# A change to a kernel

A Trainium2 kernel in Tile for eight cores. Each change is traced through the code before it is run; then its result is given, and at the end why.

## The inputs

From the reference program:

~~~python
D_MODEL = 1024
BATCH = 1
SEQ = 256
DEPTH = 2
CHUNK = 64
Q_BLOCK = 128
ROPE_THETA = 10000.0
RMS_EPS = 1e-6
D_FF = 2816
DA_HEADS = 4
DA_HEAD_DIM = 64
DA_V_DIM = 2 * DA_HEAD_DIM
DA_WIDTH = DA_HEADS * DA_V_DIM
ML_HEADS = 4
ML_QK_DIM = 64
ML_V_DIM = 128
ML_WIDTH = ML_HEADS * ML_V_DIM
ML_CONV = 4
ML_QK_COLS = 2 * ML_HEADS * ML_QK_DIM
MIX_WIDTH = DA_WIDTH + ML_WIDTH
COLS = (DA_HEADS * 2 * DA_HEAD_DIM, DA_HEADS * 2 * DA_HEAD_DIM, DA_WIDTH,
        ML_QK_COLS, ML_WIDTH, ML_WIDTH, 2 * ML_HEADS)
SPLIT_IDX = tuple(int(s) for s in np.cumsum(COLS)[:-1])
IN_COLS = int(sum(COLS))
kernel_name = 'hybrid_diffattn_mlstm_macaron'
_drawn_inputs = setup_float32
def setup_float32(seed: int = 0) -> dict:
    key = jax.random.key(0)
    ks = jax.random.split(key, 13)
    f32 = jnp.float32
    x = jax.random.normal(ks[0], (BATCH, SEQ, D_MODEL), f32)
    ffn_w_in = jax.random.normal(ks[1], (DEPTH, 2, D_MODEL, 2 * D_FF), f32) * D_MODEL ** -0.5
    ffn_w_out = jax.random.normal(ks[2], (DEPTH, 2, D_FF, D_MODEL), f32) * D_FF ** -0.5
    norm_gains = 1.0 + 0.05 * jax.random.normal(ks[3], (DEPTH, 6, D_MODEL), f32)
    mix_w_in = jax.random.normal(ks[4], (DEPTH, D_MODEL, IN_COLS), f32) * D_MODEL ** -0.5
    mix_w_out = jax.random.normal(ks[5], (DEPTH, MIX_WIDTH, D_MODEL), f32) * MIX_WIDTH ** -0.5
    da_lambda = 0.1 * jax.random.normal(ks[6], (DEPTH, 4, DA_HEAD_DIM), f32)
    da_subln_g = 1.0 + 0.05 * jax.random.normal(ks[7], (DEPTH, DA_V_DIM), f32)
    ml_conv_w = jax.random.normal(ks[8], (DEPTH, ML_CONV, ML_QK_COLS), f32) * ML_CONV ** -0.5
    ml_conv_b = 0.01 * jax.random.normal(ks[9], (DEPTH, ML_QK_COLS), f32)
    ml_gate_b = jnp.concatenate([
        0.1 * jax.random.normal(ks[10], (DEPTH, ML_HEADS), f32),
        jax.random.uniform(ks[11], (DEPTH, ML_HEADS), f32, minval=3.0, maxval=6.0)], axis=-1)
    ml_norm_g = 1.0 + 0.05 * jax.random.normal(ks[12], (DEPTH, ML_V_DIM), f32)
    return {'x': x, 'ffn_w_in': ffn_w_in, 'ffn_w_out': ffn_w_out, 'norm_gains': norm_gains,
            'mix_w_in': mix_w_in, 'mix_w_out': mix_w_out, 'da_lambda': da_lambda,
            'da_subln_g': da_subln_g, 'ml_conv_w': ml_conv_w, 'ml_conv_b': ml_conv_b,
            'ml_gate_b': ml_gate_b, 'ml_norm_g': ml_norm_g}
def setup_float32(seed=0):
    import zlib
    import numpy as np
    out = dict(_drawn_inputs(seed))
    spreads = {}
    factors = {'ml_conv_b': 7.249}
    for name, (base, spread) in spreads.items():
        noise = np.random.default_rng([zlib.crc32(name.encode()), seed]).standard_normal(out[name].shape)
        drawn = base * np.exp(spread * noise) if base else spread * noise
        out[name] = __import__('jax').numpy.asarray(drawn.astype(out[name].dtype))
    for name, factor in factors.items():
        out[name] = (out[name] * factor).astype(out[name].dtype)
    return out
def setup_inputs():
    return {k: jnp.asarray(v).astype(jnp.bfloat16) for k, v in setup_float32(0).items()}
~~~

## The kernel

This version passes the check below.

~~~python
import math
import ml_dtypes
import numpy as np
import concourse.bass as bass
from concourse import mybir
BF = mybir.dt.bfloat16
F32 = mybir.dt.float32
AF = mybir.ActivationFunctionType
OP = mybir.AluOpType
AX = mybir.AxisListType
GROUPS = [list(range(8))]
NEG = -1e30
EPS = 1e-6
D, FF, SH = 1024, 2816, 352
HID = [(0, 128), (128, 128), (256, 96)]
class Driver:
    HOP = 120
    def __init__(self, filler):
        self.filler = filler
        self.log = []
        self.free, self.events, self.threads, self.n = {}, {}, [], 0
    def add(self, gen, ready=0, prio=0):
        self.n += 1
        t = dict(gen=gen, ready=ready, prio=prio, n=self.n, op=None, val=None)
        self.threads.append(t)
        self._next(t)
    def _next(self, t):
        while True:
            try:
                op = t["gen"].send(None)
            except StopIteration:
                self.threads.remove(t)
                return
            if op[0] == "T":
                t["ready"] += op[1]
            elif op[0] == "at":
                t["ready"] = max(t["ready"], op[1])
            elif op[0] == "set":
                self.events[op[1]] = t["ready"]
            elif op[0] == "go":
                self.add(op[1], t["ready"], t["prio"] + op[2])
            else:
                t["op"] = op
                return
    def run(self):
        while self.threads:
            best = None
            for t in self.threads:
                op = t["op"]
                if op[0] == "wait":
                    if op[1] not in self.events:
                        continue
                    key = (max(t["ready"], self.events[op[1]]), -1, 0, t["n"])
                else:
                    key = (max(t["ready"], self.free.get(op[0], 0)), op[2] if len(op) > 2 else t["prio"], t["ready"], t["n"])
                if best is None or key < best[0]:
                    best = (key, t)
            assert best is not None, "threads wait for each other"
            t, op = best[1], best[1]["op"]
            start = best[0][0]
            if op[0] == "wait":
                t["ready"] = start
            else:
                gap = start - self.free.get(op[0], 600)
                if op[0] == "P" and gap > 250:
                    self.filler(int(gap / 107))
                self.free[op[0]] = start + op[1]
                if op[0] == "X":
                    self.log.append(start)
                t["ready"] = start + op[1] + self.HOP
            self._next(t)
def input_shard_spec():
    return {}
def _tables():
    bf = ml_dtypes.bfloat16
    p = np.arange(128)
    ident = np.eye(128, dtype=np.float32)
    mean = np.full((128, 128), 1.0 / 1024, np.float32)
    causal = np.where(p[:, None] <= p[None, :], 0.0, NEG).astype(np.float32)
    one = np.ones((128, 128), np.float32)
    rot = np.zeros((128, 128), np.float32)
    rot[p ^ 32, p] = 1.0
    cb = np.concatenate([ident, mean, causal, one, rot], 1).astype(bf)
    inv = 10000.0 ** (-np.arange(0, 64, 2, dtype=np.float32) / 64)
    ang = np.arange(256, dtype=np.float32)[None, :] * inv[:, None].astype(np.float32)
    c, s = np.cos(ang), np.sin(ang)
    cos = np.concatenate([c, c], 0)
    sin = np.concatenate([-s, s], 0)
    rope = np.stack([np.concatenate([cos * 0.125, cos], 0), np.concatenate([sin * 0.125, sin], 0)], 1)
    km = np.zeros((64, 2, 256), np.float32)
    for st in range(2):
        km[st, 0, st * 128:st * 128 + 64] = 1.0
        km[st, 1, st * 128 + 64:st * 128 + 128] = NEG
    sel = np.zeros((8, 2), np.float32)
    sel[:4, 0] = 1.0
    sel[4:, 1] = -1.0
    return cb, rope.astype(np.float32), km.astype(bf), sel
def kernel(tc, ins, outs):
    nc = tc.nc
    x, out = ins["x"], outs[0]
    cb_np, rope_np, km_np, sel_np = _tables()
    cb_d = nc.inline_tensor(cb_np, "tab_cb")
    rope_d = nc.inline_tensor(rope_np, "tab_rope")
    km_d = nc.inline_tensor(km_np, "tab_km")
    sel_d = nc.inline_tensor(sel_np, "tab_sel")
    pid = nc.sync.partition_id()
    head, mp = pid % 4, pid // 4
    gpid = nc.gpsimd.partition_id()
    ghead = gpid % 4
    with (
        tc.sbuf_pool(name="keep", bufs=1) as keep,
        tc.sbuf_pool(name="ffw", bufs=2) as ffw,
        tc.sbuf_pool(name="work", bufs=2) as work,
        tc.sbuf_pool(name="one", bufs=1) as one,
        tc.psum_pool(name="ps", bufs=7) as psp,
        tc.psum_pool(name="fill", bufs=1) as fillp,
        tc.manual_schedule(engines={mybir.EngineType.PE, mybir.EngineType.Activation, mybir.EngineType.DVE,
                                    mybir.EngineType.Pool}),
    ):
        cnt = [0]
        def K(shape, dt, name):
            return keep.tile(shape, dt, name=name)
        def W(shape, dt, tag):
            cnt[0] += 1
            return work.tile(shape, dt, name=f"{tag}_{cnt[0]}", tag=tag)
        def W1(shape, dt, tag):
            cnt[0] += 1
            return one.tile(shape, dt, name=f"{tag}_{cnt[0]}", tag=tag)
        def P(s, shape, dt=F32):
            cnt[0] += 1
            return psp.tile(shape, dt, name=f"ps{s}_{cnt[0]}", tag="ps")
        zero = keep.tile([128, 128], BF, name="zero")
        nc.vector.memset(zero[:], 0.0)
        idle = fillp.tile([128, 512], F32, name="idle")
        def filler(n):
            for _ in range(n):
                nc.tensor.matmul(idle[:, 0:128], lhsT=zero[:], rhs=zero[:], start=True, stop=True)
        V, S, G, T = nc.vector, nc.scalar, nc.gpsimd, nc.tensor
        gdma = nc.gpsimd.dma_start
        issued = []
        def dma(out, in_, window=720):
            kb = math.prod(out.shape) * (4 if out.dtype == F32 else 2) / 1024
            if out.shape[-1] < 256:
                kb *= 2
            ins = nc.sync.dma_start(out=out, in_=in_).ins
            tot = kb
            for prev, size in reversed(issued):
                tot += size
                if tot > window:
                    tc.add_manual_dep(ins, prev.name, mybir.DependencyInfo(
                        mybir.DependencyClass.Sync, mybir.DependencyReason.DATA), reason="loads in flight")
                    break
            issued.append((ins, kb))
        epsc = K([128, 2], F32, "epsc")
        V.memset(epsc[:, 0:1], EPS)
        V.memset(epsc[:, 1:2], math.log(EPS))
        nc.scalar.preload_act_table_set("natural_log_exp_and_others")
        xs = [K([128, D], BF, f"xs{s}") for s in range(2)]
        xo = K([32, D], BF, "xo")
        cb = K([128, 640], BF, "cb")
        dma(xs[0][:], x[0, 0:128, :], 4000)
        nc.scalar.dma_start(out=cb[:], in_=cb_d[:, :])
        gr = K([100, 128], BF, "gr")
        nc.scalar.dma_start(out=gr[0:96, :], in_=ins["norm_gains"].rearrange("l i (k d) -> (l i k) d", d=128))
        gdma(out=gr[96:98, :], in_=ins["da_subln_g"][:, :])
        gdma(out=gr[98:100, :], in_=ins["ml_norm_g"][:, :])
        ident, mean, causal, oneb, rot = (cb[:, i * 128:(i + 1) * 128] for i in range(5))
        wg, wu, wo, wt, wn, wmo = {}, {}, {}, {}, {}, {}
        def load_ffn_in(l, f, part=range(4), window=720):
            for h in part:
                for nm, dst, off in (("g", wg, 0), ("u", wu, FF)):
                    t = ffw.tile([128, 2, SH], BF, name=f"w{nm}{l}{f}{h}", tag=f"w{nm}{h}")
                    dst[l, f, h] = t
                    src = ins["ffn_w_in"][l, f, h * 256:(h + 1) * 256, bass.ds(pid * SH + off, SH)]
                    dma(t[:], src.rearrange("(k p) c -> p k c", p=128), window)
        def load_ffn_out(l, f, window=720):
            for i, (o, n) in enumerate(HID):
                t = ffw.tile([128, D], BF, name=f"wo{l}{f}{i}", tag=f"wo{i}")
                wo[l, f, i] = t
                dma(t[0:n, :], ins["ffn_w_out"][l, f, bass.ds(pid * SH + o, n), :], window)
        def load_mix_in(l):
            w = ins["mix_w_in"][l]
            t = K([128, 8, 256], BF, f"wt{l}")
            n = K([128, 8, 384], BF, f"wn{l}")
            wt[l], wn[l] = t, n
            def ld(dst, c0, width, parts):
                m = 8 // parts
                for i in range(parts):
                    dma(dst[:, i * m:(i + 1) * m, :],
                        w[i * m * 128:(i + 1) * m * 128, bass.ds(c0, width)].rearrange("(k p) c -> p k c", p=128))
            ld(t[:, :, 128:192], head * 64 + 1536, 64, 1)
            ld(t[:, :, 192:256], head * 64 + 1792, 64, 1)
            ld(t[:, :, 0:64], head * 128 + mp * 64, 64, 1)
            ld(t[:, :, 64:128], head * 128 + mp * 64 + 512, 64, 1)
            ld(n[:, :, 0:128], head * 128 + 1024, 128, 2)
            ld(n[:, :, 128:256], head * 128 + 2048, 128, 2)
            ld(n[:, :, 256:384], head * 128 + 2560, 128, 2)
        def load_mix_out(l):
            for k in (4, 5, 6, 7, 0, 1, 2, 3):
                t = K([128, D], BF, f"wm{l}{k}")
                wmo[l, k] = t
                dma(t[:], ins["mix_w_out"][l, k * 128:(k + 1) * 128, :])
        load_ffn_in(0, 0, (0, 1), 4000)
        dma(xs[1][:], x[0, 128:256, :], 4000)
        load_ffn_in(0, 0, (2, 3), 4000)
        load_ffn_out(0, 0, 4000)
        for s in range(2):
            dma(xo[s * 16:(s + 1) * 16, :], x[0, bass.ds(pid * 16 + s * 128, 16), :], 4000)
        rope = K([128, 2, 256], F32, "rope")
        selc = K([128, 2], F32, "selc")
        gdma(out=selc[:], in_=sel_d[bass.ds(gpid, 1), :].partition_broadcast(128))
        lamb, cwt, cbr, gbx, wgx, qx, kx = [], [], [], [], [], [], []
        onef = K([1, 128], F32, "onef")
        V.memset(onef[:], 1.0)
        ulhs = K([1, 256], F32, "ulhs")
        def small_loads(l, put, hd):
            wgx.append(K([128, 8, 33], BF, f"wgx{l}"))
            gbx.append(K([1, 33], BF, f"gbx{l}"))
            V.memset(wgx[l][:], 0.0)
            V.memset(gbx[l][:], 0.0)
            for g, c in ((0, 32), (1, 0)):
                put(out=wgx[l][:, :, c:c + 1],
                    in_=ins["mix_w_in"][l][:, bass.ds(hd + 3072 + g * 4, 1)].rearrange("(k p) c -> p k c", p=128))
                put(out=gbx[l][:, c:c + 1], in_=ins["ml_gate_b"][l:l + 1, bass.ds(hd + g * 4, 1)])
            a, b = K([128, 256], BF, f"qx{l}"), K([128, 256], BF, f"kx{l}")
            put(out=a[64:128, :], in_=km_d[:, 0, :])
            put(out=b[64:128, :], in_=km_d[:, 1, :])
            qx.append(a)
            kx.append(b)
            t = K([128, 4], BF, f"cw{l}")
            for g in range(2):
                put(out=t[g * 64:(g + 1) * 64, :],
                    in_=ins["ml_conv_w"][l, :, bass.ds(hd * 64 + g * 256, 64)].rearrange("j c -> c j"))
            cwt.append(t)
            t = K([1, 2, 64], BF, f"cbr{l}")
            for g in range(2):
                put(out=t[:, g, :], in_=ins["ml_conv_b"][l:l + 1, bass.ds(hd * 64 + g * 256, 64)])
            cbr.append(t)
            t = K([128, 4, 64], BF, f"lam{l}")
            put(out=t[:], in_=ins["da_lambda"][l:l + 1].partition_broadcast(128))
            lamb.append(t)
        small_loads(0, gdma, ghead)
        small_loads(1, gdma, ghead)
        load_mix_in(0)
        dma(rope[:], rope_d[:, :, :])
        load_mix_out(0)
        load_ffn_in(0, 1)
        load_ffn_out(0, 1)
        load_ffn_in(1, 0)
        load_ffn_out(1, 0)
        load_mix_in(1)
        load_mix_out(1)
        load_ffn_in(1, 1)
        load_ffn_out(1, 1)
        MM = 64
        gT = K([128, 100], F32, "gT")
        gH = K([128, 96], F32, "gH")
        res = [None, None]
        flip = [0, 0]
        def gain(l, i, t=gT):
            c = (l * 6 + i) * 8
            return t[:, c:c + 8]
        def bc(g, n):
            return g.unsqueeze(2).broadcast_to([128, 8, n])
        def r16(ap):
            return ap.rearrange("p (r t) -> p r t", t=16)
        def k16(ap):
            return ap.rearrange("p (k t) -> p k t", t=16)
        def rsqrt(src, shape, scale, tag):
            ln = W(shape, F32, tag + "l")
            yield "A", 100
            S.activation(ln[:], src, AF.Ln, scale=scale, bias=epsc[:, 0:1])
            r = W(shape, F32, tag + "r")
            yield "A", 100
            S.activation(r[:], ln[:], AF.Exp, scale=-0.5)
            return r
        def start_consts():
            yield "P", 200
            gp = P(0, [128, 100], BF)
            T.transpose(gp[:], gr[:], ident[0:100, 0:100])
            yield "D", 150
            V.tensor_copy(gT[:], gp[:])
            yield "D", 150
            V.tensor_scalar(gH[:], gT[:, 0:96], 0.5, None, OP.mult)
            yield ("set", "gains")
        def warm_up():
            yield ("at", 6500)
            yield "P", 0
        def own_residual():
            yield ("at", 13500)
            yield "P", 300
            op = P(1, [128, 8, 32], BF)
            for k in range(8):
                T.transpose(op[:, k, :], xo[:, k * 128:(k + 1) * 128], ident[0:32, 0:32])
            for s in range(2):
                t = W([128, 8, 16], F32, f"res{s}")
                yield "D", 200
                V.tensor_copy(t[:], op[:, :, s * 16:(s + 1) * 16])
                res[s] = t
        def first_norm(s):
            sq = W1([128, D], BF, f"part{s}")
            ss = W([128, 1], F32, "fss")
            yield "A", 1050
            S.activation(sq[:], xs[s][:], AF.Square, accum_out=ss[:])
            r = yield from rsqrt(ss[:], [128, 1], 1.0 / 1024, f"f{s}")
            xn = W([128, D], BF, f"rv{s}")
            yield "D", 600
            V.tensor_scalar(xn[:], xs[s][:], r[:], None, OP.mult)
            h = W([128, 8, 8, 16], BF, f"hT{s}")
            g = gain(0, 0)
            yield ("wait", "gains")
            for q in range(2):
                yield "P", 450
                tp = P(s, [128, 4, 128], BF)
                for k in range(4):
                    T.transpose(tp[:, k, :], xn[:, (q * 4 + k) * 128:(q * 4 + k + 1) * 128], ident)
                yield "D", 600
                V.tensor_tensor(h[:, :, q * 4:q * 4 + 4, :].rearrange("p r k t -> p k r t"),
                                tp[:].rearrange("p k (r t) -> p k r t", t=16),
                                g[:, q * 4:q * 4 + 4].unsqueeze(2).unsqueeze(3).broadcast_to([128, 4, 8, 16]), OP.mult)
            return h
        def exchange(dst, src, s, ns, **pat):
            yield "T", 380
            yield "X", ns
            with tc.collective(replica_groups=GROUPS, shared_outs=[dst], sems=1, stream=f"st{s}") as cc:
                (recv,) = cc.sems
                inc = cc.remote_dma_broadcast_einops(dst, src, remote_sem=recv, **pat)
                cc.wait_inc(recv, inc, acquire=[dst])
            yield "T", 100
        def mm4(n):
            return n * MM
        def ffn(l, f, s, h):
            hid = []
            if (l, f, s) == (0, 0, 0):
                gus = [[P(s, [128, 128]) for _ in range(2)] for _ in HID]
                for q in range(4):
                    for i, (o, n) in enumerate(HID):
                        yield "P", 4 * MM
                        for j, wsrc in enumerate((wg, wu)):
                            for k in range(q * 2, q * 2 + 2):
                                T.matmul(r16(gus[i][j][0:n, :]), lhsT=wsrc[l, f, q][:, k % 2, o:o + n], rhs=h[:, :, k, :],
                                         start=k == 0, stop=k == 7)
                        if q == 3:
                            hd = W([128, 128], BF, f"hd{s}{i}")
                            hid.append(hd)
                            yield ("go", silu_mul(gus[i][0][:], gus[i][1][:], hd, n, (l, f, s, i)), -1)
            for i, (o, n) in enumerate(() if hid else HID):
                gu = P(s, [128, 2, 128])
                for j, wsrc in enumerate((wg, wu)):
                    for kk in range(2):
                        yield "P", 4 * MM
                        for k in range(kk * 4, kk * 4 + 4):
                            T.matmul(r16(gu[0:n, j, :]), lhsT=wsrc[l, f, k // 2][:, k % 2, o:o + n], rhs=h[:, :, k, :],
                                     start=k == 0, stop=k == 7)
                hd = W([128, 128], BF, f"hd{s}{i}")
                hid.append(hd)
                yield ("go", silu_mul(gu[:, 0, :], gu[:, 1, :], hd, n, (l, f, s, i)), -1)
            part = W1([128, 8, 8, 16], BF, f"part{s}")
            dps = [P(s, [128, 4, 128]) for _ in range(2)]
            for i, (o, n) in enumerate(HID):
                yield ("wait", (l, f, s, i))
                for q in range(2):
                    yield "P", 4 * MM, -3 + s
                    for dd in range(4):
                        d = q * 4 + dd
                        T.matmul(dps[q][:, dd, :], lhsT=wo[l, f, i][0:n, d * 128:(d + 1) * 128], rhs=hid[i][0:n, :],
                                 start=i == 0 and dd == 0, stop=i == 2 and dd == 3)
                    if i == 2:
                        yield ("go", evac(part, dps[q], q * 2, (l, f, s, "e", q * 2)), -1)
                        yield ("go", evac(part, dps[q], q * 2 + 1, (l, f, s, "e", q * 2 + 1)), -1)
            for q in range(4):
                yield ("wait", (l, f, s, "e", q))
            rv = W([128, 8, 128], BF, f"rv{s}")
            yield from exchange(rv[:], part[:].rearrange("p s k t -> p s (k t)"), s, 728, rearrange="R p S f -> S p R f")
            H = P(s, [128, 128])
            for rr in range(2):
                yield "P", 4 * MM, -4
                for r in range(rr * 4, rr * 4 + 4):
                    T.matmul(H[:], lhsT=ident, rhs=rv[:, r, :], start=r == 0, stop=r == 7)
            return H
        def gate_up(gate, up, pr, n, ev):
            yield "D", 200
            V.tensor_copy(pr[0:n, :], up[0:n, :])
            yield "D", 200
            V.tensor_tensor(pr[0:n, :], gate[0:n, :], pr[0:n, :], OP.mult)
        def silu_mul(gate, up, hd, n, ev):
            s, i = ev[2], ev[3]
            e = W([128, 128], F32, f"se{s}")
            pr = W([128, 128], F32, f"sg{s}")
            yield ("go", gate_up(gate, up, pr, n, ev), 0)
            yield "A", 160
            S.activation(e[0:n, :], gate[0:n, :], AF.Exp, scale=-1.0)
            yield "A", 180
            S.activation(e[0:n, :], e[0:n, :], AF.Ln, bias=1.0)
            yield "A", 180
            S.activation(e[0:n, :], e[0:n, :], AF.Exp, scale=-1.0)
            yield "D", 200
            V.tensor_tensor(hd[0:n, :], e[0:n, :], pr[0:n, :], OP.mult)
            yield ("set", ev)
        def evac(part, dp, q, ev):
            o_ap = part[:, :, q * 2:q * 2 + 2, :].rearrange("p s k t -> p k s t")
            i_ap = dp[:, q % 2 * 2:q % 2 * 2 + 2, :].rearrange("p k (s t) -> p k s t", t=16)
            if q % 2 == 0:
                yield "A", 270
                S.activation(o_ap, i_ap, AF.Copy)
            else:
                yield "D", 340
                V.tensor_copy(o_ap, i_ap)
            yield ("set", ev)
        def colstat(s, sq, n=16):
            yield "P", 230, -4
            ms = idle[:, 128 + s * 64 + flip[s] * 32:128 + s * 64 + flip[s] * 32 + n]
            flip[s] ^= 1
            for k in range(8):
                T.matmul(ms, lhsT=mean, rhs=sq[:, k, :], start=k == 0, stop=k == 7)
            return ms
        def hg_of(H, hg, g):
            yield "D", 200
            V.tensor_tensor(hg[:], k16(H[:]), bc(g, 16), OP.mult)
        def post(l, s, H, gi, half, nxt):
            sq = W([128, 8, 16], BF, f"psq{s}")
            yield "A", 160
            S.activation(sq[:], k16(H[:]), AF.Square)
            hg = W([128, 8, 16], F32, f"hg{s}")
            yield ("go", hg_of(H, hg, gain(l, gi, gH if half else gT)), 0)
            ms = yield from colstat(s, sq)
            rs = yield from rsqrt(ms, [128, 16], 1.0, f"n{s}")
            t = W([128, 8, 16], F32, f"pt{s}")
            yield "D", 200
            V.tensor_tensor(t[:], hg[:], rs[:].unsqueeze(1).broadcast_to([128, 8, 16]), OP.mult)
            if nxt is None:
                fo = W([128, 16, 8], BF, f"fo{s}")
                yield "D", 200
                V.tensor_tensor(fo[:].rearrange("p t k -> p k t"), t[:], res[s][:], OP.add)
                return fo
            r = W([128, 8, 16], F32, f"res{s}")
            yield "D", 200
            V.tensor_tensor(r[:], t[:], res[s][:], OP.add)
            res[s] = r
            sq2 = W([128, 8, 16], BF, f"psq2{s}")
            yield "A", 160
            S.activation(sq2[:], r[:], AF.Square)
            xg = W([128, 8, 16], F32, f"xg{s}")
            yield ("go", xg_of(r, xg, gain(*nxt)), 0)
            ms2 = yield from colstat(s, sq2)
            rs2 = yield from rsqrt(ms2, [128, 16], 1.0, f"n{s}")
            hn = W([128, 8, 16], BF, f"hn{s}")
            yield "D", 200
            V.tensor_tensor(hn[:], xg[:], rs2[:].unsqueeze(1).broadcast_to([128, 8, 16]), OP.mult)
            h = W([128, 8, 8, 16], BF, f"hT{s}")
            yield from exchange(h[:].rearrange("p r k t -> p r (k t)"), hn[:].rearrange("p k t -> p (k t)"), s, 728,
                                repeat="R p f -> S p R f")
            return h
        def xg_of(r, xg, g):
            yield "D", 200
            V.tensor_tensor(xg[:], r[:], bc(g, 16), OP.mult)
        mc = {}
        def mix_consts(l, at):
            yield ("at", at)
            yield ("wait", "gains")
            if l:
                yield ("wait", "rep1")
            lam_init = 0.8 - 0.6 * math.exp(-0.3 * l)
            pr = W([128, 2, 64], F32, "lpr")
            yield "D", 200
            V.tensor_tensor(pr[:], lamb[l][:, 0:4:2, :], lamb[l][:, 1:4:2, :], OP.mult)
            sm = W([128, 2], F32, "lsm")
            yield "D", 200
            V.tensor_reduce(sm[:], pr[:], AX.X, OP.add)
            ex = W([128, 2], F32, "lex")
            yield "A", 100
            S.activation(ex[:], sm[:], AF.Exp)
            lam = W([128, 1], F32, "llam")
            yield "D", 100
            V.tensor_tensor(lam[:], ex[:, 0:1], ex[:, 1:2], OP.subtract)
            coef = K([128, 1], F32, f"coef{l}")
            yield "D", 100
            V.tensor_scalar(lam[:], lam[:], lam_init, selc[:, 1:2], OP.add, OP.mult)
            yield "D", 100
            V.tensor_tensor(coef[:], lam[:], selc[:, 0:1], OP.add)
            cwf = K([128, 4], F32, f"cwf{l}")
            yield "D", 100
            V.tensor_copy(cwf[:], cwt[l][:])
            dj = K([128, 4, 128], BF, f"dj{l}")
            for j in range(4):
                yield "D", 130
                V.tensor_scalar(dj[:, j, :], ident, cwf[:, j:j + 1], None, OP.mult)
            gs = K([128, 1], F32, f"gs{l}")
            yield "D", 100
            V.tensor_scalar(gs[:], gT[:, 96 + l:97 + l], 1.0 - lam_init, None, OP.mult)
            xc = K([128, 3 + 256], BF, f"xc{l}")
            yield "D", 100
            V.memset(xc[:, 0:3], 0.0)
            mc[l] = dict(
                coef=coef, dj=dj, gs=gs, xc=xc, mqk=K([64, 2, 256], BF, f"mqk{l}"), mlg=gT[:, 98 + l:99 + l],
                v=K([128, 2, 256], BF, f"vv{l}"), sc=K([1, 2, 256], F32, f"scan{l}"), uc={},
            )
            yield ("set", ("mc", l))
        def mix_gate(l, s, h, ev, out):
            c = mc[l]
            tk = slice(s * 128, (s + 1) * 128)
            gp = P(s, [33, 128])
            for kk in range(2):
                yield "P", 4 * MM
                for k in range(kk * 4, kk * 4 + 4):
                    T.matmul(r16(gp[:]), lhsT=wgx[l][:, k, :], rhs=h[:, :, k, :], start=k == 0, stop=False)
            T.matmul(gp[:], lhsT=gbx[l][:], rhs=oneb[0:1, :], start=False, stop=True)
            a = W([1, 128], F32, "ga")
            yield "A", 160
            S.activation(a[:], gp[0:1, :], AF.Abs)
            ig = W([1, 128], F32, "gi")
            yield "D", 200
            V.tensor_copy(ig[:], gp[32:33, :])
            e = W([1, 128], F32, "ge")
            yield "A", 160
            S.activation(e[:], a[:], AF.Exp, scale=-1.0)
            ln = W([1, 128], F32, "gl")
            yield "A", 160
            S.activation(ln[:], e[:], AF.Ln, bias=1.0)
            lf = W([1, 128], F32, "gf")
            yield "D", 200
            V.scalar_tensor_tensor(lf[:], gp[0:1, :], 0.0, ln[:], OP.min, OP.subtract)
            sc = c["sc"]
            b0 = 0.0 if s == 0 else sc[:, 0, 127:128]
            m0 = 0.0 if s == 0 else sc[:, 1, 127:128]
            if s:
                yield ("wait", (l, 0, "scan"))
            yield "D", 350
            V.tensor_tensor_scan(sc[:, 0, tk], onef[0:1, :], lf[:], b0, OP.mult, OP.add)
            yield "D", 350
            V.tensor_tensor_scan(sc[:, 1, tk], lf[:], ig[:], m0, OP.add, OP.max)
            yield ("set", ev + ("scan",))
            yield "D", 200
            V.tensor_tensor(ulhs[0:1, tk], ig[:], sc[:, 0, tk], OP.subtract)
            nM = W([1, 128], F32, "nM")
            yield "D", 200
            V.tensor_tensor(nM[:], sc[:, 0, tk], sc[:, 1, tk], OP.subtract)
            yield ("go", mix_ucol(l, s, ev, sc[:, 1, tk], out), 0)
            yield "P", (2 * s + 1) * 270 + 70, -2
            ub = P(s, [128, s + 1, 128])
            for j in range(s + 1):
                T.matmul(ub[:, j, :], lhsT=onef[0:1, :], rhs=nM[:], start=True, stop=j < s)
            T.matmul(ub[:, s, :], lhsT=ident, rhs=causal, start=False, stop=True)
            ee = W([128, s + 1, 128], F32, f"ee{s}")
            yield ("wait", ev + ("uc",))
            yield ("wait", (l, 0, "uc"))
            for j in range(s + 1):
                yield "A", 180
                S.activation(ee[:, j, :], ub[:, j, :], AF.Exp, bias=c["uc"][j][:])
            out["ee"] = ee
            yield ("set", ev + ("ee",))
        def mix_ucol(l, s, ev, m, out):
            c = mc[l]
            yield "P", 80, -2
            up = idle[:, 384 + s:385 + s]
            T.matmul(up, lhsT=ulhs[:, s * 128:(s + 1) * 128], rhs=onef[0:1, 0:1], start=True, stop=True)
            uc = W([128, 1], F32, f"uc{s}")
            yield "A", 100
            S.activation(uc[:], up, AF.Copy)
            c["uc"][s] = uc
            yield ("set", ev + ("uc",))
            fr = W([1, 128], BF, "fr")
            yield "A", 160
            S.activation(fr[:], m, AF.Exp, scale=-2.0, bias=epsc[0:1, 1:2])
            yield "P", MM
            fl = P(s, [128, 128])
            T.matmul(fl[:], lhsT=oneb[0:1, :], rhs=fr[:], start=True, stop=True)
            out["fl"] = fl
            yield ("set", ev + ("fl",))
        def mix_o(l, s, h, ev, out):
            c = mc[l]
            hk = W1([128, 8, 128], BF, f"part{s}")
            yield "D", 340
            V.tensor_copy(hk[:].rearrange("p k (r t) -> p r k t", t=16), h[:])
            n1 = P(s, [128, 256])
            for kk in range(4):
                yield "P", 4 * MM, 2 + 4 * s
                for k in range(kk * 2, kk * 2 + 2):
                    T.matmul(n1[:], lhsT=hk[:, k, :], rhs=wn[l][:, k, 0:256], start=k == 0, stop=k == 7)
            yield "A", 270
            S.activation(c["v"][:, s, :], n1[:], AF.Copy)
            yield ("set", ev + ("v",))
            mo = P(s, [128, 128])
            for kk in range(2):
                yield "P", 4 * MM, 2 + 4 * s
                for k in range(kk * 4, kk * 4 + 4):
                    T.matmul(r16(mo[:]), lhsT=wn[l][:, k, 256:384], rhs=h[:, :, k, :], start=k == 0, stop=k == 7)
            so = W([128, 128], F32, "so")
            yield "A", 160
            S.activation(so[:], mo[:], AF.Exp, scale=-1.0)
            yield "A", 160
            S.activation(so[:], so[:], AF.Ln, bias=1.0)
            sg = W([128, 128], F32, "sg")
            yield "A", 160
            S.activation(sg[:], so[:], AF.Exp, scale=-1.0)
            out["sg"] = sg
            yield ("set", ev + ("sg",))
        def mix_ml(l, s, h, ev, out, snd):
            c = mc[l]
            nb = s + 1
            tk = slice(s * 128, (s + 1) * 128)
            p3 = P(s, [128, 128])
            for kk in range(2):
                yield "P", 4 * MM
                for k in range(kk * 4, kk * 4 + 4):
                    T.matmul(r16(p3[:]), lhsT=wt[l][:, k, 128:256], rhs=h[:, :, k, :], start=k == 0, stop=k == 7)
            xc = c["xc"]
            yield "A", 160
            S.activation(xc[:, 3 + s * 128:3 + (s + 1) * 128], p3[:], AF.Copy)
            yield ("set", ev + ("xc",))
            yield ("wait", (l, 0, "xc"))
            cv = P(s, [64, 2, 128])
            yield "P", 10 * MM
            for g in range(2):
                for j in range(4):
                    T.matmul(cv[:, g, :], lhsT=c["dj"][:, j, g * 64:(g + 1) * 64], rhs=xc[:, s * 128 + j:s * 128 + j + 128],
                             start=j == 0, stop=False)
                T.matmul(cv[:, g, :], lhsT=cbr[l][0:1, g, :], rhs=oneb[0:1, :], start=False, stop=True)
            ce = W([64, 2, 128], F32, "ce")
            yield "A", 270
            S.activation(ce[:], cv[:], AF.Exp, scale=-1.0)
            yield "A", 270
            S.activation(ce[:], ce[:], AF.Ln, bias=1.0)
            cr = W([64, 2, 128], F32, "cr")
            yield "A", 270
            S.activation(cr[:], ce[:], AF.Exp, scale=-1.0)
            mqk = c["mqk"]
            yield "D", 340
            V.tensor_tensor(mqk[:, :, tk], cr[:], cv[:], OP.mult)
            yield ("set", ev + ("mqk",))
            yield ("wait", (l, 0, "mqk"))
            yield "P", nb * MM
            sm = P(s, [128, nb, 128])
            for j in range(nb):
                T.matmul(sm[:, j, :], lhsT=mqk[:, 1, j * 128:(j + 1) * 128], rhs=mqk[:, 0, tk], start=True, stop=True)
            yield ("wait", ev + ("ee",))
            ww = W([128, nb, 128], BF, f"ww{s}")
            yield "D", 200 * nb
            V.scalar_tensor_tensor(ww[:], sm[:], 0.125, out["ee"][:], OP.mult, OP.mult)
            yield ("wait", ev + ("v",))
            yield ("wait", (l, 0, "v"))
            yield "P", 2 * nb * MM
            nd = P(s, [128, 2, 128])
            for j in range(nb):
                T.matmul(nd[:, 0, :], lhsT=c["v"][:, j, 128:256], rhs=ww[:, j, :], start=j == 0, stop=j == s)
            for j in range(nb):
                T.matmul(nd[:, 1, :], lhsT=oneb, rhs=ww[:, j, :], start=j == 0, stop=j == s)
            sq = W([128, 128], BF, "zsq")
            yield "A", 160
            S.activation(sq[:], nd[:, 0, :], AF.Square)
            d2 = W([128, 128], F32, "zd2")
            yield "A", 160
            S.activation(d2[:], nd[:, 1, :], AF.Square)
            yield ("wait", ev + ("fl",))
            yield ("wait", ev + ("sg",))
            yield "P", MM
            ms = P(s, [128, 128])
            T.matmul(ms[:], lhsT=mean, rhs=sq[:], start=True, stop=True)
            yield "D", 200
            V.scalar_tensor_tensor(d2[:], d2[:], EPS, out["fl"][:], OP.mult, OP.max)
            yield "D", 200
            V.scalar_tensor_tensor(d2[:], ms[:], 8.0, d2[:], OP.mult, OP.add)
            yield "A", 160
            S.activation(d2[:], d2[:], AF.Ln)
            za = W([128, 128], F32, "za")
            yield "D", 200
            V.scalar_tensor_tensor(za[:], nd[:, 0, :], c["mlg"], out["sg"][:], OP.mult, OP.mult)
            yield "A", 160
            S.activation(d2[:], d2[:], AF.Exp, scale=-0.5)
            yield "D", 200
            V.tensor_tensor(snd[:, :, 1, :], r16(za[:]), r16(d2[:]), OP.mult)
            yield ("set", ev + ("ml",))
        def rope_cos(t1, p1, tk):
            yield "D", 200
            V.tensor_tensor(t1[:], p1[:], rope[:, 0, tk], OP.mult)
        def mix_da(l, s, h, ev, snd):
            c = mc[l]
            nb = s + 1
            nk = nb * 128
            tk = slice(s * 128, (s + 1) * 128)
            p1 = P(s, [128, 128])
            for kk in range(2):
                yield "P", 4 * MM
                for k in range(kk * 4, kk * 4 + 4):
                    T.matmul(r16(p1[:]), lhsT=wt[l][:, k, 0:128], rhs=h[:, :, k, :], start=k == 0, stop=k == 7)
            pb = W([128, 128], BF, f"pb{s}")
            yield "A", 160
            S.activation(pb[:], p1[:], AF.Copy)
            t1 = W([128, 128], F32, "rt1")
            yield ("go", rope_cos(t1, p1, tk), 0)
            yield "P", MM
            p2 = P(s, [128, 128])
            T.matmul(p2[:], lhsT=rot, rhs=pb[:], start=True, stop=True)
            t2 = W([128, 128], F32, "rt2")
            yield "D", 200
            V.tensor_tensor(t2[:], p2[:], rope[:, 1, tk], OP.mult)
            yield "D", 200
            V.tensor_tensor(qx[l][0:64, tk], t1[0:64, :], t2[0:64, :], OP.add)
            yield "D", 200
            V.tensor_tensor(kx[l][0:64, tk], t1[64:128, :], t2[64:128, :], OP.add)
            yield ("set", ev + ("kx",))
            yield ("wait", (l, 0, "kx"))
            yield "P", nb * MM
            sd = P(s, [128, nk])
            T.matmul(sd[:], lhsT=qx[l][:, tk], rhs=kx[l][:, 0:nk], start=True, stop=True)
            nm = W([128, 1], F32, "nm")
            yield "D", 200 * nb
            V.tensor_reduce(nm[:], sd[:], AX.X, OP.max, negate=True)
            pe = W([128, nk], BF, f"pe{s}")
            sl = W([128, 1], F32, "sl")
            yield "A", 100 + 160 * nb
            S.activation(pe[:], sd[:], AF.Exp, bias=nm[:], accum_out=sl[:])
            rl = W([128, 1], F32, "rl")
            yield "D", 80
            V.reciprocal(rl[:], sl[:])
            dg = W([128, 128], BF, "dg")
            yield "D", 200
            V.tensor_scalar(dg[:], ident, rl[:], c["coef"][:], OP.mult, OP.mult)
            yield "P", nb * MM
            tpd = P(s, [128, nb, 128])
            for j in range(nb):
                T.matmul(tpd[:, j, :], lhsT=pe[:, j * 128:(j + 1) * 128], rhs=dg[:], start=True, stop=True)
            pT = W([128, nb, 128], BF, f"pT{s}")
            yield "A", 30 + 130 * nb
            S.activation(pT[:], tpd[:], AF.Copy)
            yield ("wait", ev + ("v",))
            yield ("wait", (l, 0, "v"))
            yield "P", nb * MM
            oT = P(s, [128, 128])
            for j in range(nb):
                T.matmul(oT[:], lhsT=c["v"][:, j, 0:128], rhs=pT[:, j, :], start=j == 0, stop=j == s)
            yield "A", 160
            S.activation(snd[:, :, 0, :], r16(oT[:]), AF.Copy)
            yield ("set", ev + ("da",))
        def mixer(l, s, h):
            c = mc[l]
            ev = (l, s)
            out = {}
            snd = W([128, 8, 2, 16], BF, f"snd{s}")
            yield ("go", mix_gate(l, s, h, ev, out), 0)
            yield ("go", mix_ml(l, s, h, ev, out, snd), 0)
            yield ("go", mix_da(l, s, h, ev, snd), 0)
            yield ("go", mix_o(l, s, h, ev, out), 0)
            yield ("wait", ev + ("ml",))
            yield ("wait", ev + ("da",))
            yield ("set", ev + ("snd",))
            rc = W([128, 8, 2, 16], BF, f"rc{s}")
            yield from exchange(rc[:].rearrange("p r a t -> p r (a t)"), snd[:].rearrange("p r a t -> p r (a t)"), s, 182,
                                rearrange="R p S f -> S p R f")
            o = W([128, 4, 16], F32, f"oo{s}")
            yield "D", 140
            V.tensor_tensor(o[:], rc[:, 0:4, 0, :], rc[:, 4:8, 0, :], OP.add)
            osq = W([128, 4, 16], BF, f"osq{s}")
            yield "A", 130
            S.activation(osq[:], o[:], AF.Square)
            H = P(s, [128, 128])
            om = idle[:, 256 + s * 64:320 + s * 64]
            yield "P", 50
            T.matmul(om, lhsT=mean, rhs=osq[:].rearrange("p n t -> p (n t)"), start=True, stop=True)
            ors = yield from rsqrt(om, [128, 64], 8.0, f"o{s}")
            yy = W([128, 4, 16], BF, f"yy{s}")
            yield "D", 200
            V.scalar_tensor_tensor(yy[:], o[:], c["gs"][:], ors[:].rearrange("p (n t) -> p n t", t=16), OP.mult, OP.mult)
            for d in range(8):
                if d % 4 == 0:
                    yield "P", 880
                for kk in range(8):
                    k = (kk + 4) % 8
                    rhs = yy[:, k, :] if k < 4 else rc[:, k - 4, 1, :]
                    T.matmul(H[:, d * 16:(d + 1) * 16], lhsT=wmo[l, k][:, d * 128:(d + 1) * 128], rhs=rhs,
                             start=kk == 0, stop=kk == 7)
            return H
        def finish(s, fo):
            tp = P(s, [128, 128], BF)
            yield "P", 100
            T.transpose(tp[:], fo[:].rearrange("p t k -> p (t k)"), ident)
            ft = W([128, 128], BF, f"ft{s}")
            yield "D", 200
            V.tensor_copy(ft[:], tp[:])
            fin = W([128, 8, 128], BF, f"rv{s}")
            yield from exchange(fin[:], ft[:], s, 728, repeat="R p f -> S p R f")
            dst = out[0, s * 128:(s + 1) * 128, :].rearrange("(r t) (k d) -> (t k) r d", t=16, d=128)
            nc.sync.dma_start(out=dst, in_=fin[:])
        def stream(s):
            yield ("at", 2900 + 3300 * s)
            h = yield from first_norm(s)
            if s == 0:
                yield ("at", 7500)
            for l in range(2):
                H = yield from ffn(l, 0, s, h)
                h = yield from post(l, s, H, 1, True, (l, 2))
                yield ("wait", ("mc", l))
                H = yield from mixer(l, s, h)
                h = yield from post(l, s, H, 3, False, (l, 4))
                H = yield from ffn(l, 1, s, h)
                yield ("set", f"rep{l + 1}{'' if s else 'a'}")
                h = yield from post(l, s, H, 5, True, (1, 0) if l == 0 else None)
            yield from finish(s, h)
        drv = Driver(filler)
        drv.add(start_consts(), 2500)
        drv.add(warm_up())
        drv.add(stream(0), 0, 0)
        drv.add(stream(1), 0, 4)
        drv.add(own_residual())
        drv.add(mix_consts(0, 15000))
        drv.add(mix_consts(1, 30000))
        drv.run()
~~~

## The check

Each version is built for the chip and then run in the instruction-level simulator with its race detector on. The run must end, and the outputs must be finite and agree with the reference within bounds. A version can fail by a data race, a semaphore race, a deadlock, NaN or inf, wrong values, a read of memory that it has not written, or a refusal by the build. The simulator fills memory that was never written with NaN and refuses most reads of bytes that still belong to an earlier tile. Tile gives a tile its slot at its first write; tiles of one tag take their slots in the order in which the code first writes them, while other ready work may be reordered; a deadlock over slots is found when the kernel is built. The race detector takes semaphore waits and drains, with what follows from them, as order. Queue order serves between TensorE's matmuls and transposes, except in the row-tile case below; on another engine it does not order a compute instruction's write after an earlier compute instruction's read, whatever the distance. It also counts as data races, when nothing orders them, two engines on one PSUM bank and 32-partition quadrant, reads included; two matmuls from different row tiles of one tiling mode into one bank and quadrant; and two Pool instructions in which different Q7 cores both read or both write the same 16 partitions, the cores being counted from each operand's start partition. A wait on an engine's compute instruction covers its earlier compute instructions. Most reads of SBUF or PSUM bytes last written under another tensor's name are refused, padding included.

## Change 1, to the kernel above

~~~diff
--- before.py
+++ after.py
@@ -21,7 +21,7 @@
         self.free, self.events, self.threads, self.n = {}, {}, [], 0
     def add(self, gen, ready=0, prio=0):
         self.n += 1
-        t = dict(gen=gen, ready=ready, prio=prio, n=self.n, op=None, val=None)
+        t = dict(gen=gen, ready=ready, prio=prio, n=self.n, op=None, last=None)
         self.threads.append(t)
         self._next(t)
     def _next(self, t):
@@ -32,8 +32,10 @@
                 self.threads.remove(t)
                 return
             if op[0] == "T":
+                t["last"] = None
                 t["ready"] += op[1]
             elif op[0] == "at":
+                t["last"] = None
                 t["ready"] = max(t["ready"], op[1])
             elif op[0] == "set":
                 self.events[op[1]] = t["ready"]
@@ -52,14 +54,15 @@
                         continue
                     key = (max(t["ready"], self.events[op[1]]), -1, 0, t["n"])
                 else:
-                    key = (max(t["ready"], self.free.get(op[0], 0)), op[2] if len(op) > 2 else t["prio"], t["ready"], t["n"])
+                    ready = t["ready"] - (self.HOP if op[0] == "P" and t["last"] == "P" else 0)
+                    key = (max(ready, self.free.get(op[0], 0)), op[2] if len(op) > 2 else t["prio"], t["ready"], t["n"])
                 if best is None or key < best[0]:
                     best = (key, t)
             assert best is not None, "threads wait for each other"
             t, op = best[1], best[1]["op"]
             start = best[0][0]
             if op[0] == "wait":
-                t["ready"] = start
+                t["ready"], t["last"] = start, None
             else:
                 gap = start - self.free.get(op[0], 600)
                 if op[0] == "P" and gap > 250:
@@ -68,6 +71,7 @@
                 if op[0] == "X":
                     self.log.append(start)
                 t["ready"] = start + op[1] + self.HOP
+                t["last"] = op[0]
             self._next(t)
 def input_shard_spec():
     return {}
@@ -385,8 +389,8 @@
             V.tensor_tensor(pr[0:n, :], gate[0:n, :], pr[0:n, :], OP.mult)
         def silu_mul(gate, up, hd, n, ev):
             s, i = ev[2], ev[3]
-            e = W([128, 128], F32, f"se{s}")
-            pr = W([128, 128], F32, f"sg{s}")
+            e = W1([128, 128], F32, f"se{s}{i}")
+            pr = W1([128, 128], F32, f"sg{s}{i}")
             yield ("go", gate_up(gate, up, pr, n, ev), 0)
             yield "A", 160
             S.activation(e[0:n, :], gate[0:n, :], AF.Exp, scale=-1.0)
~~~

### Trace

1. Hunks in order.
 - `add`: the record field `val` becomes `last`, starting at None.
 - `_next`: `T` and `at` set `last` to None.
 - `run`: a thread whose previous engine op was `P` bids for `P` at `t["ready"] - HOP`; a taken `wait` clears `last`; a taken op stores its engine letter. These touch no buffer, only the emission order and the filler count.
 - `silu_mul`: `e` and `pr` move from `work` (bufs=2, tags `se{s}`, `sg{s}`) to `one` (bufs=1, tags `se{s}{i}`, `sg{s}{i}`), shape [128,128] F32.

2. Is `val` read anywhere? In the printed driver `t["val"]` appears only in `add`. Generators are advanced by `send(None)`. Nothing misses it.

3. Can the lower bid start an op before its engine is free? The key is `max(ready, self.free.get(op[0], 0))`. After a P op from 7810 with cost 256, `free["P"]` is 8066 and `t["ready"]` is 8186. The new bid is 8066, so `gap` is 0. Gap is never negative, and the filler loop gets either no call or a positive count. Since `go` and `set` leave `last` alone, a P op following either keeps the rebate, as intended. These numbers feed no semaphore; the order of real accesses is derived from the traced tiles.

4. Can the reordered driver starve an event? Each `wait` is on a `set` that itself needs only engines and earlier events. Priority changes which op goes next, but every op is eventually chosen. The assertion "threads wait for each other" depends on the event graph, which is unaltered.

5. Python values passed outside events: `res[s]` is the bare one. `post` reads `res[s][:]` with no wait on `own_residual`, which starts at 13500. Does the faster PE order make stream 0 arrive first?
 - `first_norm(0)` from 2900: square to 4070, two ACT steps to 4510, scale to 5230, then P 450, D 600, P 450, D 600 with hops, about 7810.
 - Twelve P chunks of 256 are now contiguous: 7810 to 10882.
 - The `silu_mul` for i=0 becomes ready near 10490; that for i=2 ends near 12950. The last down-projection chunks end near 14440, evacuation near 15000.
 - Exchange: T 380, X 728, hop, T 100, about 16400. H takes 512, then Square, `colstat`, Ln, Exp and two DVE steps follow, so the residual add lies after 18000.
 - `own_residual`: P 300 from about 13600, prio 0, ahead of stream 1's prio 4; its two copies finish near 15200 even with some delay.
 More than a microsecond is left, so `res[s]` is a tile when it is indexed. Stream 1 is later still.

6. Other bare values: `c["uc"]` is guarded by `yield ("wait", (l, 0, "uc"))`, `out["ee"]`, `out["fl"]` and `out["sg"]` by their events, `mc[l]` by `("mc", l)`. These hold for any order.

7. PSUM slots: tag `ps` has 7. Emission order fixes the first-write order on PE, so a hang needs seven held tiles that each await a later PE instruction. First `ffn(0,0,0)`: six `gus` tiles are held through twelve chunks. Stream 1's transposes, ready near 8530, formerly fell in the 120 gaps. Now stream 0 ties on start and wins by prio 0 against 4, so the transposes come at 10882. Then six `gus` and one `tp` make seven; all `gus` matmuls are already emitted, and their readers (Exp, copy, multiply) need no PE work. `dps[0]` and `dps[1]` come after event (0,0,0,0), at which all three readers of `gus[0]` have been emitted: four `gus`, one `tp`, two `dps`, seven again. Any extra allocation waits only on ACT and DVE.

8. Mixer slots. At start `mix_gate`, `mix_ml` and `mix_da` share a priority; the tie falls to unrebated `t["ready"]`, so gate kk=1 (ready 376 later) yields to `p3` and `p1` as before. Three partial tiles, then `n1` at prio 2 as fourth. Later stream 0 holds `fl` until after `ms`, `nd` until `sg`, and `mo` partially. Stream 1 in its ffn can hold two partial `dps` and an unread `gu`: six, plus one new. When stream 1 reaches its mixer, `gp`, `p3`, `p1` stand beside stream 0's `fl`, `nd`, `mo`: six, plus one. Stream 1's `n1` has prio 6 and stream 0's `mo` prio 2, and contiguous chunks finish `mo` sooner. No eighth PE-dependent hold appears on the traced path, though this is an estimate rather than an exhaustive schedule.

9. Accumulation groups. Could a different order put one group's `start` inside another in a bank? Groups broken by yields (`gus`, `gu`, `dps`, `H`, `n1`, `mo`, `gp`, `p3`, `p1`) each own a tile, padded to a bank. In `gu`, j=1 starts after j=0 has stopped. In `dps`, only i=0, dd=0 starts, and the other columns find clear bits. The Trainium skill's PSUM page says `first_mm` clears the whole bank's bits, which matters for `idle`; there `colstat`, `om`, `up` and each filler matmul are emitted without a yield inside a group, so no group is split.

10. `idle` data. The filler writes columns 0:128, `colstat` 128:256, `om` 256:384, `up` 384:386. Whatever number of fillers runs, columns stay disjoint. Reads by ACT against PE writes in that bank are tracked by bank.

11. The new tags. For s=0, i=0, `e` is first written by Exp on ACT and `pr` by `gate_up` on DVE; both are last read by the multiply into `hd`. The next tile of `se00` is first written in the following ffn, after an exchange whose input depends on that multiply. One slot therefore suffices. Formerly i=2 had to wait for i=0 in two slots; that wait disappears. For i=2, writes and reads are both `0:n` with n=96, so no unwritten partition is read. `gate_up` is queued before `e`'s first Exp; the final multiply could be emitted before it only if the child were delayed beyond three ACT steps. The child has two DVE steps of 200 plus hops, against three ACT steps of 160, 180, 180 plus hops. It was spawned first at the same ready time and takes the thread's lower n on ties only among spawned threads, but the parent trails by some 240. This race of emissions predates the change; ACT contention among three chains adds slack on the parent's side, DVE contention on the child's. Stream 0's DVE load there is lightest, and contiguous PE spaces the chains by chunk time, 256 apart in the first ffn and 1024 apart later.

12. Space. `se`/`sg` took 4 x 2 x 512 = 4096 B and now take 12 x 512 = 6144 B, growth 2 KiB. A rough sum: keep 81.7 kB, ffw 34.8 kB, work about 69 kB, one 10.2 kB, about 191 KiB. The SBUF page leaves about 208 KiB. It fits.

13. Weighing: operands and engines are unaltered, every wait still follows from tile accesses, and the new tags loosen slots. The riskiest new access is the `ps` first write by stream 1's delayed transpose beside six `gus`; it closes because all `gus` matmuls precede it. What remains is an unenumerated PSUM slot cycle in the overlapping mixers. The forecast is a pass, with a slot deadlock as the runner-up.

Verdict before the run: it passes the check (chance of passing: 79 in 100).

### Result

The version passed the check.

## Why change 1 passed

A near version deadlocked:

~~~text
concourse.bass_interp.DeadlockException: Deadlock detected!
Tile se0_29_484 (needed by I-498, InstActivation from kernel.py::396) is waiting for a slot of tag 'se0' of pool 'work' (bufs=2); all of that tag's slots are held by se0_23_468, se0_26_475.
Tile sg0_30_485 (needed by I-499, InstTensorCopy from kernel.py::387) is waiting for a slot of tag 'sg0' of pool 'work' (bufs=2); all of that tag's slots are held by sg0_24_469, sg0_27_476.
Tile wg100_257 (needed by I-258, InstDMACopy from kernel.py::149) is waiting for a slot of tag 'wg0' of pool 'ffw' (bufs=2); all of that tag's slots are held by wg000_135, wg010_235.
[cut]
~~~

From that version to this one:

~~~diff
--- before.py
+++ after.py
@@ -390,6 +390,6 @@
         def silu_mul(gate, up, hd, n, ev):
             s, i = ev[2], ev[3]
-            e = W([128, 128], F32, f"se{s}")
-            pr = W([128, 128], F32, f"sg{s}")
+            e = W1([128, 128], F32, f"se{s}{i}")
+            pr = W1([128, 128], F32, f"sg{s}{i}")
             yield ("go", gate_up(gate, up, pr, n, ev), 0)
             yield "A", 160
~~~

The likeliest place to break is slot reuse among the three `silu_mul` threads of `ffn(0, 0, 0)`. Both versions carry the `HOP` rebate, so the last three PE chunks come 256 apart. Let r be the time at which the thread for i=0 becomes ready. On ACT its Ln runs from about r+416 to r+596, so its last Exp is ready at r+716. The first Exp for i=2 is ready at r+512 and is emitted near r+596, ahead of it. On DVE, `V.tensor_copy(pr[0:n, :], up[0:n, :])` for i=2 is emitted near r+656 and likewise precedes i=0's final multiply, ready no earlier than r+1016.

With `W` and two buffers, i=2 needs i=0's slot. That slot is freed by the multiply, which sits behind the waiting copy on DVE and also needs the Exp behind the waiting ACT instruction. The near version's message names exactly these: I-498 and I-499, with i=0 and i=1 holding the slots. The `wg0` line is likely downstream.

`W1([128, 128], F32, f"se{s}{i}")` and its `sg` twin give each i its own slot. Its next user is a later ffn, emitted only after `yield ("wait", (l, f, s, i))`, hence after that multiply. The deciding rule, from the tool's message and the code: the queues of the engines that `tc.manual_schedule` lists keep code order, so on them a slot's release must not stand behind its waiter.

On a chip. No chip run of this version is shown, and a pass in the simulator leaves that open.

The trace in hindsight. The forecast was right. Step 11 decides it and has the reuse right: one slot per i suffices because the next user follows the multiply. It says "Formerly i=2 had to wait for i=0 in two slots; that wait disappears", but misses that under the new spacing that wait would be a cycle through the ACT and DVE queues, so the true risk is closed without being recognised.

Step 11 is false in "It was spawned first": `gate_up` is added from inside `silu_mul`, so its `n` is the higher one and on a tie the first Exp is emitted before its copy. The 240 trail recounts correctly (880 against 640).

Step 7's premise that a hang "needs seven held tiles that each await a later PE instruction" is too narrow: a holder's reader can itself stand behind a waiting instruction on ACT or DVE, as in the near version.

The pass settles step 8's admitted estimate and step 13's doubt: no PSUM slot cycle arises in this build.

To carry over. When a change alters the emission order of overlapping threads that share a tag, list the queue of each engine that `tc.manual_schedule` lists and check that no first write waiting for a slot precedes an instruction that the slot's release needs.
